# Last retention head's normalisation and the gate tanh moved into the attention output projection, with a new PSUM bank rotation there and a filler matmul in the second layer's first feed-forward product

A Trainium2 kernel in Tile, reviewed for correctness before it was run.

## The reference

~~~python
import jax, jax.numpy as jnp
from jax import lax
import numpy as np
D_MODEL = 1024
BATCH = 1
SEQ = 256
DEPTH = 2
N_META = 16
BLOCK = 128
WINDOW = 128
RET_HEADS = 8
RET_QK_DIM = D_MODEL // 16
RET_V_DIM = D_MODEL // 8
ATT_Q_HEADS = 8
ATT_KV_HEADS = 2
ATT_GROUP = ATT_Q_HEADS // ATT_KV_HEADS
ATT_HEAD_DIM = D_MODEL // 16
ROPE_DIM = ATT_HEAD_DIM // 4
ROPE_THETA = 500000.0
XPOS_THETA = 10000.0
D_FF = 4 * D_MODEL
EPS = 1e-6
NEG_INF = -1e30
RET_QK = RET_HEADS * RET_QK_DIM
RET_V = RET_HEADS * RET_V_DIM
ATT_Q = ATT_Q_HEADS * ATT_HEAD_DIM
ATT_KV = ATT_KV_HEADS * ATT_HEAD_DIM
SPLITS = (RET_QK, RET_QK, RET_V, RET_V, ATT_Q, ATT_KV, ATT_KV, D_MODEL, D_MODEL)
D_IN = sum(SPLITS)
kernel_name = "hybrid_retention_swa_gated_encoder"
def rms_norm(x, g):
    xf = x.astype(jnp.float32)
    y = xf * lax.rsqrt(jnp.mean(xf * xf, axis=-1, keepdims=True) + EPS)
    return (y * g.astype(jnp.float32)).astype(x.dtype)
def rotate(x, pos, theta, rot_dim):
    half = rot_dim // 2
    freqs = jnp.power(jnp.float32(theta), -jnp.arange(0, rot_dim, 2, dtype=jnp.float32) / rot_dim)
    ang = pos.astype(jnp.float32)[:, None] * freqs[None, :]
    cos = jnp.cos(ang)[:, None, :]
    sin = jnp.sin(ang)[:, None, :]
    xf = x.astype(jnp.float32)
    x1, x2 = xf[..., :half], xf[..., half:rot_dim]
    out = jnp.concatenate([x1 * cos - x2 * sin, x2 * cos + x1 * sin, xf[..., rot_dim:]], axis=-1)
    return out.astype(x.dtype)
def retention_dir(q, k, v, log_gamma, include_diag):
    C = q.shape[-2]
    idx = jnp.arange(C, dtype=jnp.float32)
    rel = idx[:, None] - idx[None, :]
    lg = log_gamma[:, None, None]
    mask = (rel >= 0) if include_diag else (rel > 0)
    decay_in = jnp.where(mask[None], jnp.exp(lg * jnp.maximum(rel, 0.0)[None]), 0.0)
    s = jnp.einsum('bhncd,bhnkd->bhnck', q, k) * decay_in[:, None]
    o_in = jnp.einsum('bhnck,bhnke->bhnce', s, v)
    k_dec = k * jnp.exp(lg * (C - 1 - idx)[None, :])[:, None, :, :].transpose(0, 1, 3, 2)
    kv = jnp.einsum('bhncd,bhnce->bhnde', k_dec, v)
    chunk_decay = jnp.exp(log_gamma * C)[:, None, None]
    def step(state, kv_n):
        return state * chunk_decay + kv_n, state
    init = jnp.zeros(kv.shape[:2] + kv.shape[3:], jnp.float32)
    _, s_prev = lax.scan(step, init, jnp.moveaxis(kv, 2, 0))
    s_prev = jnp.moveaxis(s_prev, 0, 2)
    q_dec = q * jnp.exp(lg * (idx + 1.0)[None, :])[:, None, :, :].transpose(0, 1, 3, 2)
    o_x = jnp.einsum('bhncd,bhnde->bhnce', q_dec, s_prev)
    return o_in + o_x
def retention_branch(q, k, v, gate, log_decay, pad):
    B, L = q.shape[:2]
    Lp = L + pad
    nc = Lp // BLOCK
    pos = jnp.arange(L)
    q = rotate(q, pos, XPOS_THETA, RET_QK_DIM) * (RET_QK_DIM ** -0.5)
    k = rotate(k, pos, XPOS_THETA, RET_QK_DIM)
    def chunk(t):
        t = jnp.pad(t.astype(jnp.float32), ((0, 0), (pad, 0), (0, 0), (0, 0)))
        return t.reshape(B, nc, BLOCK, t.shape[2], t.shape[3]).transpose(0, 3, 1, 2, 4)
    qc, kc, vc = chunk(q), chunk(k), chunk(v)
    flip = lambda t: t[:, :, ::-1, ::-1]
    o = retention_dir(qc, kc, vc, log_decay[0], True) + flip(
        retention_dir(flip(qc), flip(kc), flip(vc), log_decay[1], False))
    o = o.transpose(0, 2, 3, 1, 4).reshape(B, Lp, RET_HEADS, RET_V_DIM)[:, pad:]
    mu = jnp.mean(o, axis=-1, keepdims=True)
    var = jnp.mean(jnp.square(o - mu), axis=-1, keepdims=True)
    o = (o - mu) * lax.rsqrt(var + EPS)
    o = o.reshape(B, L, RET_V).astype(gate.dtype)
    return o * jax.nn.silu(gate)
def attention_branch(q, k, v, sink, pad):
    B, L = q.shape[:2]
    Lp = L + pad
    nb = Lp // BLOCK
    pos = jnp.arange(L)
    q = rotate(q, pos, ROPE_THETA, ROPE_DIM)
    k = rotate(k, pos, ROPE_THETA, ROPE_DIM)
    meta_k, meta_v = k[:, :N_META], v[:, :N_META]
    qb = jnp.pad(q, ((0, 0), (pad, 0), (0, 0), (0, 0))).reshape(
        B, nb, BLOCK, ATT_KV_HEADS, ATT_GROUP, ATT_HEAD_DIM)
    ext = ((0, 0), (pad + BLOCK, BLOCK), (0, 0), (0, 0))
    kb = jnp.pad(k, ext).reshape(B, nb + 2, BLOCK, ATT_KV_HEADS, ATT_HEAD_DIM)
    vb = jnp.pad(v, ext).reshape(B, nb + 2, BLOCK, ATT_KV_HEADS, ATT_HEAD_DIM)
    def band(t):
        return jnp.concatenate([t[:, :-2], t[:, 1:-1], t[:, 2:]], axis=2)
    kband, vband = band(kb), band(vb)
    qpos = jnp.arange(nb)[:, None] * BLOCK + jnp.arange(BLOCK)[None, :]
    kpos = (jnp.arange(nb)[:, None] - 1) * BLOCK + jnp.arange(3 * BLOCK)[None, :]
    valid = ((kpos[:, None, :] >= pad + N_META) & (kpos[:, None, :] < Lp)
             & (jnp.abs(qpos[:, :, None] - kpos[:, None, :]) <= WINDOW))
    scale = ATT_HEAD_DIM ** -0.5
    s_band = jnp.einsum('bnqgrd,bnkgd->bngrqk', qb, kband).astype(jnp.float32) * scale
    s_band = jnp.where(valid[None, :, None, None], s_band, NEG_INF)
    s_meta = jnp.einsum('bnqgrd,bmgd->bngrqm', qb, meta_k).astype(jnp.float32) * scale
    s_sink = jnp.broadcast_to(sink.astype(jnp.float32).reshape(1, 1, ATT_KV_HEADS, ATT_GROUP, 1, 1),
                              s_meta.shape[:-1] + (1,))
    p = jax.nn.softmax(jnp.concatenate([s_sink, s_meta, s_band], axis=-1), axis=-1).astype(v.dtype)
    o = (jnp.einsum('bngrqm,bmgd->bnqgrd', p[..., 1:1 + N_META], meta_v)
         + jnp.einsum('bngrqk,bnkgd->bnqgrd', p[..., 1 + N_META:], vband))
    return o.reshape(B, Lp, ATT_Q)[:, pad:]
def setup_inputs(seed: int = 0) -> dict:
    key = jax.random.key(seed)
    ks = jax.random.split(key, 14)
    f = jnp.float32
    nrm = lambda k, shape, s: jax.random.normal(k, shape, f) * s
    heads = np.arange(RET_HEADS)
    base = np.log(-np.log(1.0 - 2.0 ** (-5.0 - heads))).astype(np.float32)
    return {
        "x": nrm(ks[0], (BATCH, SEQ, D_MODEL), 1.0),
        "meta_tokens": nrm(ks[1], (N_META, D_MODEL), 1.0),
        "w_in": nrm(ks[2], (DEPTH, D_MODEL, D_IN), D_MODEL ** -0.5),
        "w_ret_o": nrm(ks[3], (DEPTH, RET_V, D_MODEL), RET_V ** -0.5),
        "w_att_o": nrm(ks[4], (DEPTH, ATT_Q, D_MODEL), ATT_Q ** -0.5),
        "w_mix_o": nrm(ks[5], (DEPTH, D_MODEL, D_MODEL), D_MODEL ** -0.5),
        "w_ff1": nrm(ks[6], (DEPTH, D_MODEL, D_FF), D_MODEL ** -0.5),
        "w_ff2": nrm(ks[7], (DEPTH, D_FF, D_MODEL), D_FF ** -0.5),
        "norm_mix_pre": 1.0 + nrm(ks[8], (DEPTH, D_MODEL), 0.02),
        "norm_mix_post": 1.0 + nrm(ks[9], (DEPTH, D_MODEL), 0.02),
        "norm_ff_pre": 1.0 + nrm(ks[10], (DEPTH, D_MODEL), 0.02),
        "norm_ff_post": 1.0 + nrm(ks[11], (DEPTH, D_MODEL), 0.02),
        "ret_decay": jnp.asarray(base)[None, None, :] + nrm(ks[12], (DEPTH, 2, RET_HEADS), 0.05),
        "attn_sink": nrm(ks[13], (DEPTH, ATT_Q_HEADS), 0.5),
    }
def reference(x, meta_tokens, w_in, w_ret_o, w_att_o, w_mix_o, w_ff1, w_ff2,
              norm_mix_pre, norm_mix_post, norm_ff_pre, norm_ff_post, ret_decay, attn_sink):
    B = x.shape[0]
    h = jnp.concatenate([jnp.broadcast_to(meta_tokens[None].astype(x.dtype), (B, N_META, D_MODEL)), x], axis=1)
    L = h.shape[1]
    pad = (-L) % BLOCK
    for l in range(DEPTH):
        u = rms_norm(h, norm_mix_pre[l])
        proj = u @ w_in[l]
        parts, off = [], 0
        for size in SPLITS:
            parts.append(proj[..., off:off + size])
            off += size
        q_r, k_r, v_r, g_r, q_a, k_a, v_a, gate_r, gate_a = parts
        log_decay = -jnp.exp(ret_decay[l].astype(jnp.float32))
        y_r = retention_branch(q_r.reshape(B, L, RET_HEADS, RET_QK_DIM),
                               k_r.reshape(B, L, RET_HEADS, RET_QK_DIM),
                               v_r.reshape(B, L, RET_HEADS, RET_V_DIM),
                               g_r, log_decay, pad) @ w_ret_o[l]
        y_a = attention_branch(q_a.reshape(B, L, ATT_Q_HEADS, ATT_HEAD_DIM),
                               k_a.reshape(B, L, ATT_KV_HEADS, ATT_HEAD_DIM),
                               v_a.reshape(B, L, ATT_KV_HEADS, ATT_HEAD_DIM),
                               attn_sink[l], pad) @ w_att_o[l]
        mix = (jax.nn.sigmoid(gate_r) * y_r + jax.nn.sigmoid(gate_a) * y_a) @ w_mix_o[l]
        h = h + rms_norm(mix, norm_mix_post[l])
        u = rms_norm(h, norm_ff_pre[l])
        ff = jnp.square(jax.nn.relu(u @ w_ff1[l])) @ w_ff2[l]
        h = h + rms_norm(ff, norm_ff_post[l])
    return h[:, N_META:]
_drawn_inputs = setup_inputs
def setup_inputs(seed=0):
    import zlib
    import numpy as np
    out = dict(_drawn_inputs(seed))
    spreads = {}
    factors = {'norm_ff_pre': 2.819, 'norm_ff_post': 3.083, 'attn_sink': 8.0, 'norm_mix_post': 2.899}
    for name, (base, spread) in spreads.items():
        noise = np.random.default_rng([zlib.crc32(name.encode()), seed]).standard_normal(out[name].shape)
        drawn = base * np.exp(spread * noise) if base else spread * noise
        out[name] = __import__('jax').numpy.asarray(drawn.astype(out[name].dtype))
    for name, factor in factors.items():
        out[name] = (out[name] * factor).astype(out[name].dtype)
    return out
~~~

## The kernel before

This version passed the check below.

Parts that the change does not touch are left out, as marked.

~~~python
from contextlib import ExitStack
import numpy as np
import concourse.bass as bass
import concourse.tile as tile
from concourse import mybir
from concourse._compat import with_exitstack
F32 = mybir.dt.float32
F32R = mybir.dt.float32r
F16 = mybir.dt.float16
BF16 = mybir.dt.bfloat16
AF = mybir.ActivationFunctionType
ALU = mybir.AluOpType
PSUM = bass.MemoryType.PSUM
P = 128
D = 1024
KD = D // P
SEQ = 256
NM = 16
T = SEQ + NM
DEPTH = 2
WIN = 128
FF = 4 * D
KF = FF // P
UNITS = 46 + 4 + 8 + 8 + 32 + 32
TW = 400
ROW = 320
LAG = 4
F = [8, 9, 6, 6, 2, 7, 2, 5, 4]
BEHIND = 4
SUM = 8
LAG0 = 4
WARM = 10
MATS = ["eye", "cen", "o1024", "o128", "blk"]
@with_exitstack
def encoder(ctx: ExitStack, tc: tile.TileContext, order, w, h_in, gains, dec, decm, sink, sinkm, tabs, mats, esel, masks, rel, relm, grow, out):
    nc = tc.nc
    V, A, PE, G = nc.vector, nc.scalar, nc.tensor, nc.gpsimd
    mul, add, sub, mn = ALU.mult, ALU.add, ALU.subtract, ALU.min
    def pool(name, bufs=1, **kw):
        return ctx.enter_context(tc.tile_pool(name=name, bufs=bufs, **kw))
# ... lines 41 to 47 left out
    BANKS = {"a": 3, "s": 2, "t": 2, "o": 1}
    turn = [0]
    ring.tile([P, 48], F32, name="gap", bufs=1)
    def slot(i, name, shape=(KD, T), dt=F32):
        return big.tile([P] + list(shape), dt, tag=f"b{i}", name=name)
# ... lines 53 to 58 left out
    def bank(tag, shape=None):
        t = psum.tile([P, 512], F32, tag=tag, name="ps_" + tag, bufs=BANKS[tag])
# ... lines 61 to 68 left out
        return v
    def wide():
        turn[0] += 1
        return "asatats"[turn[0] % 7]
    def f(t):
        return t.bitcast(F32)
    def stt(o, a, s, b, op0=mul, op1=mul):
        V.scalar_tensor_tensor(out=o, in0=a, scalar=s, in1=b, op0=op0, op1=op1)
    def split(xh, xl, x):
        A.activation(xh, x, AF.Copy)
        V.tensor_tensor(out=xl, in0=x, in1=f(xh), op=sub)
    def load(ap, dt=F32, name=None):
        t = const.tile(list(ap.shape), dt, name=name)
# ... lines 82 to 86 left out
    def fetch(parts=1):
        i = count["load"]
        count["load"] += 1
        raw = ring.tile([P, D], F32, tag="raw", name="raw", bufs=3)
# ... lines 91 to 96 left out
    def unit(*name):
# ... lines 98 to 102 left out
        wh = ring.tile([P, D], F32R, tag="wh", name="wh")
        wl = ring.tile([P, D], F32R, tag="wl", name="wl")
# ... lines 105 to 110 left out
        return wh, wl
    def mm3(ps, ah, al, bh, bl, first=True, last=True):
        PE.matmul(ps, ah, bh, start=first, stop=False)
        PE.matmul(ps, ah, bl, start=False, stop=False)
        return PE.matmul(ps, al, bh, start=False, stop=last)
    deferred = []
    def flush():
        while deferred:
            deferred.pop(0)()
    def product(x, c0, tag, *name):
        wh, wl = unit(*name)
        ps = bank(tag, [T])
        for k in range(KD):
# ... lines 124 to 128 left out
            yield ins, ps
    def proj(x, c0, tag, *name):
        for _, ps in product(x, c0, tag, *name):
            pass
# ... lines 133 to 142 left out
    idle = const.tile([P, P], F32, name="idle")
# ... lines 144 to 153 left out
    def rsqrt(y1, ms, c0):
        y = two.tile([P, T], F32, tag="t1", name="y")
        w2 = two.tile([P, T], F32, tag="t2", name="w2")
# ... lines 157 to 160 left out
    h = const.tile([P, KD, T], F32, name="h")
    g = const.tile([P, DEPTH, 4, KD], F32, name="g")
# ... lines 163 to 180 left out
    eps = const.tile([P, 1], F32, name="eps")
    V.memset(eps, 1e-6)
    def square(src, c0):
        sq = two.tile([P, T], F32, tag="sq", name="sq", bufs=3)
        A.activation(sq[:, c0:], src, AF.Square)
        return sq
    def enter(l, n, c0, update):
        x = [tokens(i, "u" + "hl"[i], at=32 - 16 * l) for i in range(2)]
        ss = one.tile([P, T], F32, tag="ss", name="ss")
        lag = KD if n else LAG0
        def accumulate(k):
            sq = square(h[:, k, c0:], c0)
            if k == 0:
                V.tensor_scalar(out=ss[:, c0:], in0=sq[:, c0:], scalar1=8e-6, scalar2=None, op0=add)
            else:
                V.tensor_tensor(out=ss[:, c0:], in0=ss[:, c0:], in1=sq[:, c0:], op=add)
        for k in range(KD):
            if update:
                update(k)
            gk = g[:, l, n, k:k + 1]
            A.activation(x[0][:, k, c0:], h[:, k, c0:], AF.Copy, scale=gk)
            stt(x[1][:, k, c0:], h[:, k, c0:], gk, f(x[0][:, k, c0:]), op1=sub)
            if k >= lag:
                accumulate(k - lag)
        if update and n == 0:
            for k in range(KD - lag, KD):
                accumulate(k)
        return x, ss, accumulate
    def lead():
        x = [tokens(i, "u" + "hl"[i]) for i in range(2)]
        s8 = slot(7, "s8")
        ss = one.tile([P, T], F32, tag="ss", name="ss")
        ps = [bank("asas"[m], [T]) for m in range(4)]
        behind = {}
        def put(e, method, *args, **kw):
            if e in behind:
                with tc.issue_after(behind[e]):
                    ins = method(*args, **kw)
            else:
                ins = method(*args, **kw)
            behind[e] = ins.ins
        def squares(j):
            put("A", A.activation, s8[:, 2 * j:2 * j + 2], h[:, 2 * j:2 * j + 2], AF.Square)
        def add_squares(j):
            put("V", V.scalar_tensor_tensor, out=s8[:, 0:2], in0=s8[:, 0:2], scalar=4e-6 if j == 1 else 0.0, in1=s8[:, 2 * j:2 * j + 2], op0=add, op1=add)
        for k in range(KD):
            j, c = k // 2, slice(k % 2 * 512, k % 2 * 512 + 512)
            if k % 2 == 0:
                order.append(("lead", j))
                wh = ring.tile([P, D], F32R, tag="wh", name="wh")
                wl = ring.tile([P, D], F32R, tag="wl", name="wl")
            gk = g[:, 0, 0, k:k + 1]
            put("A", A.activation, wh[:, c], leads[j][:, c], AF.Copy)
            put("A", A.activation, x[0][:, k], h[:, k], AF.Copy, scale=gk)
            put("V", V.scalar_tensor_tensor, out=x[1][:, k], in0=h[:, k], scalar=gk, in1=f(x[0][:, k]), op0=mul, op1=sub)
            put("V", V.tensor_tensor, out=wl[:, c], in0=leads[j][:, c], in1=f(wh[:, c]), op=sub)
            if k in (3, 5, 7):
                squares((k - 3) // 2)
            if k in (6, 7):
                add_squares(k - 5)
            for m in range(4):
                o = k % 2 * 512 + m * P
                mm3(ps[m], wh[:, o:o + P], wl[:, o:o + P], x[0][:, k], x[1][:, k], k == 0, k == KD - 1)
        squares(3)
        add_squares(3)
        put("V", V.tensor_tensor, out=ss, in0=s8[:, 0], in1=s8[:, 1], op=add)
        held[len(order)] = [behind["V"]]
        return x, ss, ps
    def leave(l, n, c0, products, init=None):
        yg = slot(4, "yg")
        ss = one.tile([P, T], F32, tag="ss", name="ss2")
        for m, ps in products:
            sq = square(ps[:, c0:], c0)
            A.activation(yg[:, m, c0:], ps[:, c0:], AF.Copy, scale=g[:, l, n, m:m + 1])
            if m == 0 and init is None:
                V.tensor_scalar(out=ss[:, c0:], in0=sq[:, c0:], scalar1=8e-6, scalar2=None, op0=add)
            elif m < KD - 1:
                V.tensor_tensor(out=ss[:, c0:], in0=(init if m == 0 else ss)[:, c0:], in1=sq[:, c0:], op=add)
        y1 = one.tile([P, T], F32, tag="rb", name="y1")
        ms = mean([ss, sq], c0)
        warm(10)
        y, w2, sq = rsqrt(None, ms, c0)
        held[len(order) + 3] = [sq.ins]
        def update(k):
            yk = yg[:, k, c0:]
            if k == 0:
# ... lines 267 to 269 left out
                stt(y1[:, c0:], w2[:, c0:], 3.0, y[:, c0:], op0=sub)
            else:
                stt(yk, yk, -0.5, y1[:, c0:])
                V.tensor_tensor(out=h[:, k, c0:], in0=h[:, k, c0:], in1=yk, op=add)
        return update
    mat = {}
    def zeros(shape, name, dt=F32):
        t = const.tile(shape, dt, name=name)
        nc.gpsimd.memset(f(t) if dt == F32R else t, 0.0)
        return t
    kblk = [zeros([P, 4, 4, 32], f"kblk{i}", F32R) for i in range(3)]
# ... lines 281 to 286 left out
    def late_constants():
# ... lines 288 to 299 left out
        skn = const.tile(list(sk.shape), F32, name="skn")
        skmn = const.tile(list(skm.shape), F32, name="skmn")
# ... lines 302 to 306 left out
    for l in range(DEPTH):
        c0 = 16 * l
        if l == 0:
            u, ss, early = lead()
        else:
            u, ss, _ = enter(l, 0, 0, update)
            early = [proj(u, 0, "asas"[i], "v_r", i) for i in range(4)]
        if l == 0:
            mat_sb = load(mats, name="mats")
            mat.update((n, mat_sb[:, i]) for i, n in enumerate(MATS))
            o128 = one.tile([P, P], F32R, tag="o128", name="o128")
            G.tensor_copy(o128, mat["o128"])
        tab = one.tile([P, 4, T], F32, tag="tab", name="tab")
        nc.sync.dma_start(tab, tabs)
        rb = one.tile([P, T], F32, tag="rb", name="rb")
        *_, sq = rsqrt(rb, mean([ss], 0), 0)
        if l == 0:
            held[len(order) + 2] = [sq.ins]
        early.append(proj(u, 0, "a", "v_r", 4))
        ready = {}
        if l == 0:
            ready[5] = one.tile([P, T], F32, tag="vat", name="vt5")
            V.scalar_tensor_tensor(out=ready[5], in0=proj(u, 0, "t", "v_r", 5), scalar=-0.5, in1=rb, op0=mul, op1=mul)
        def rotated(ps, base, perm, cc):
            sl = slice(cc, T)
            t1 = two.tile([P, T], F32, tag="t1", name="t1")
            t2 = two.tile([P, T], F32, tag="t2", name="t2")
            V.tensor_tensor(out=t1[:, sl], in0=ps[:, sl], in1=tab[:, base + 1, sl], op=mul)
            V.stream_shuffle(t2[:, sl], t1[:, sl], perm)
            V.tensor_tensor(out=t1[:, sl], in0=ps[:, sl], in1=tab[:, base, sl], op=mul)
            V.tensor_tensor(out=t2[:, sl], in0=t1[:, sl], in1=t2[:, sl], op=add)
            return t2
        pads = slot("10a", "pads", (768,))
# ... lines 340 to 343 left out
        vm = one.tile([P, 8, P], F32R, tag="vm", name="vm")
# ... lines 345 to 350 left out
        ka = [one.tile([P, T], F32R, tag=f"ka{i}", name="ka") for i in range(2)]
        halves = slice(0, 64), slice(64, 128)
        qa = slot(8, "qa", (2, 4, T), F32R)
        vat = one.tile([P, T], F32, tag="vat", name="vat")
        tpv = {}
        scaled = []
        def value_r(hh):
            q, m = hh // 4, hh % 4
            if m == 0:
                tpv[q] = bank("s", [4, P]), [bank("t") for _ in range(2)]
            tpm, tps = tpv[q]
            vt = ready.get(hh)
            if vt is None:
                vt = two.tile([P, T], F32, tag="t1", name="vt")
                last = V.scalar_tensor_tensor(out=vt, in0=early.pop(0) if early else proj(u, 0, "a", "v_r", hh), scalar=-0.5, in1=rb, op0=mul, op1=mul)
                scaled.append(last.ins)
            mine = vtm[:, m]
            G.tensor_copy(mine[:, :, 16 * (m % 2):16 * (m % 2) + 16], fourfold(vt[:, 0:16]))
            def centre():
                for c in range(2):
                    PE.matmul(tps[c][:, m * P:(m + 1) * P], vt[:, 16 + c * P:16 + (c + 1) * P], mat["cen"], start=True, stop=True)
                PE.matmul(tpm[:, m], mine, mat["cen"], start=True, stop=True)
                if m == 3:
                    for c in range(2):
# ... lines 375 to 382 left out
        def key_a():
            r = rotated(proj(u, 0, "a", "k_a", 0), 2, XOR8, 0)
            for a in range(2):
                for b in range(2):
# ... lines 387 to 391 left out
        def query_a(t):
            r = rotated(proj(u, c0, "a", "q_a", t), 2, XOR8, c0)
            for a in range(2):
                hi, lo = halves[a], halves[1 - a]
                A.activation(qa[hi, a, t, c0:], r[hi, c0:], AF.Copy, scale=-0.125)
                stt(qa[lo, a, t, c0:], r[hi, c0:], -0.125, f(qa[hi, a, t, c0:]), op1=sub)
            if l == 0:
# ... lines 399 to 402 left out
        for hh in range(5):
            value_r(hh)
        with tc.issue_after(scaled[-1]):
            for i in (2, 3):
                stt(tab[:, i], tab[:, i], -0.5, rb)
        key_a()
        for i in range(3):
            value_r(5 + i)
            query_a(i)
        stt(vat, proj(u, 0, "a", "v_a", 0), -0.5, rb)
        query_a(3)
        with tc.issue_after(scaled[-1]):
            for i in range(2):
                stt(tab[:, i], tab[:, i], -0.5, rb)
        vmp = one.tile([P, P], F32R, tag="vmp", name="vmp")
        for gg in range(2):
            G.tensor_copy(vblk[64 * gg:64 * gg + 64, :, 16 * gg:16 * gg + 16], fourfold(vat[64 * gg:64 * gg + 64, 0:16]))
        tp = bank("t")
        for c in range(2):
            PE.transpose(tp[:, c * P:(c + 1) * P], vat[:, 16 + c * P:16 + (c + 1) * P], mat["eye"])
        PE.transpose(tp[:, 256:384], vblk, mat["eye"])
        for c in range(2):
            V.tensor_copy(va[c], tp[:, c * P:(c + 1) * P].rearrange("p (a b) -> p a b", a=2))
        V.tensor_copy(vmp, tp[:, 256:384])
        for r in odds:
            V.tensor_tensor(out=vmp[r], in0=tp[r, 256:384], in1=f(vmp[r]), op=sub)
        qk = [slot(3 + i, "qk", (2, 4, T), F32R) if i == 0 else slot(9, "qkl", (2, 4, T), F32R) for i in range(2)]
        ao = tokens(5, "ao", (2, 4), 32 - c0)
        ql = slot("10b", "ql", (4, T), F32R), ql1
        nc.gpsimd.memset(f(ql[0][halves[1]]), 0.0)
        gt = slot(4, "gt")
        thr = slot(6, "thr")
        gate = {"g_r": rows(gt), "gate_r": rows(thr)}
        queue = []
        for t in range(4):
# ... lines 438 to 441 left out
        def finish(name, i, ps):
            if name in gate:
                if i == len(gate[name]):
                    gate[name] += half("10b", "tha")
                stt(gate[name][i][:, c0:], ps[:, c0:], -0.5, rb[:, c0:])
            else:
                j, cc = (0, c0) if name == "q_r" else (1, 0)
                r = rotated(ps, 0, XOR16, cc)
                for a in range(2):
# ... lines 451 to 453 left out
                    if j:
                        V.tensor_tensor(out=qk[1][lo, a, i, cc:], in0=r[hi, cc:], in1=f(x), op=sub)
                        G.tensor_copy(kblk[a][:, i, :, 16 * a:16 * a + 16], fourfold(f(qk[1][:, a, i, 0:16])))
                        G.tensor_copy(kblk[2][hi, i, :, 16 * a:16 * a + 16], fourfold(f(x[:, 0:16])))
                    else:
                        A.activation(qk[0][lo, a, i, cc:], r[hi, cc:], AF.Copy)
                        V.tensor_tensor(out=ql[a][hi, i, cc:], in0=r[hi, cc:], in1=f(x), op=sub)
        def fill(n):
            for _ in range(n):
                if not current:
                    if not queue:
                        return
                    name, i = queue.pop(0)
                    cc = 0 if name == "k_r" else c0
                    current.append((name, i, product(u, cc, "a", name, i), [0]))
                name, i, gen, done = current[0]
                ins, ps = next(gen)
                anchor[0] = ins.ins
                done[0] += 1
                if done[0] == KD:
                    list(gen)
                    current.pop()
                    finish(name, i, ps)
        def behind():
            return tc.issue_after(anchor[0])
        def softmax(ps, mk, sn, rs):
            m1 = four.tile([P, 1], F32, tag="m1", name="m1")
            sm = four.tile([P, 1], F32, tag="sm", name="sm")
            ex = two.tile([P, T + 1], F32, tag="tt", name="ex")
            A.activation(ps[:, T:T + 1], sn, AF.Copy)
            V.tensor_tensor_reduce(out=ps[:, :T], in0=ps[:, :T], in1=mk, scale=1.0, scalar=sn, op0=add, op1=mn, accum_out=m1)
            A.activation(ex, ps[:, :T + 1], AF.Exp, scale=-1.0, bias=m1, accum_out=sm)
            V.reciprocal(rs, sm)
            return ex
        fill(F[8])
        if l == 0:
            ps = bank("s")
            for t in range(4):
                PE.matmul(ps[:, :T], qblk[:, t * P:(t + 1) * P], ka0, start=t == 0, stop=t == 3)
            rs = four.tile([P, 1], F32, tag="rs", name="rs")
            ex = softmax(ps, mask[:, 2], skmn[:, l:l + 1], rs)
            V.tensor_scalar(out=pm, in0=ex[:, :T], scalar1=rs, scalar2=None, op0=mul)
            for c in range(4):
                V.tensor_tensor(
                    out=pmblk.rearrange("p (t c g k) -> p t c g k", t=4, c=4, g=2)[:, :, c],
                    in0=mat["blk"].rearrange("p (t g k) -> p t g k", t=4, g=2),
                    in1=pm[:, 0:16].unsqueeze(1).unsqueeze(1).to_broadcast([P, 4, 2, 16]),
                    op=mul,
                )
            tp = bank("t", [2, P])
            for c in range(2):
                PE.transpose(tp[:, c], pm[:, 16 + c * P:16 + (c + 1) * P], mat["eye"])
            V.tensor_copy(pmt.rearrange("p (a b) -> p a b", a=2), tp)
        pmk, pns, pts = {}, {}, {}
        def score(hh):
            t, gg = hh // 2, hh % 2
            if gg == 0:
                pmk[t] = two.tile([P, 2, 4, 32], F32, tag="pmk", name="pmk")
            pns[hh] = []
            for it in range(2):
                ps = bank("s")
                sl = slice(16 + it * P, 16 + (it + 1) * P)
                PE.matmul(ps[:, :T], qa[:, gg, t, sl], ka[gg], start=True, stop=False)
                PE.matmul(ps[:, :T], qa[:, gg, t, sl], kal[:, gg], start=False, stop=True)
                rs = four.tile([P, 1], F32, tag="rs", name="rs")
                ex = softmax(ps, mask[:, it], skn[:, l, hh:hh + 1], rs)
                G.tensor_scalar(out=pmk[t][:, it, :, 16 * gg:16 * gg + 16], in0=fourfold(ex[:, 0:16]), scalar1=rs, scalar2=None, op0=mul)
                pn = four.tile([P, SEQ], F32, tag="sd", name="pn")
                A.activation(pn, ex[:, 16:T], AF.Copy, scale=rs)
                pns[hh].append(pn)
        def turned(hh):
            tp = bank("t", [2, 2, P])
            for it in range(2):
                for c in range(2):
                    PE.transpose(tp[:, c, it], pns[hh][it][:, c * P:(c + 1) * P], mat["eye"])
            pt = four.tile([P, 2, T], F32, tag="pt", name="pt", bufs=3)
            A.activation(pt[:, :, 16:].rearrange("p c (i q) -> p c i q", i=2), tp, AF.Copy)
            if l == 0:
                G.tensor_copy(pt[:, :, 0:16], pmt.rearrange("p (a b) -> p a b", a=2)[:, :, 16 * hh:16 * hh + 16])
            pts[hh] = pt
            if hh % 2:
                t = hh // 2
                tp = bank("t", [T])
                for it in range(2):
                    PE.transpose(tp[:, 16 + it * P:16 + (it + 1) * P], pmk[t][:, it], mat["eye"])
                if l == 0:
                    PE.matmul(tp[:, 0:16], pmblk[:, P * t:P * t + P], es_sb, start=True, stop=True)
                ptm = two.tile([P, T], F32R, tag="tb", name="ptm")
                A.activation(ptm[:, c0:], tp[:, c0:], AF.Copy)
                V.tensor_tensor(out=ptm[lows, c0:], in0=tp[lows, c0:], in1=f(ptm[lows, c0:]), op=sub)
                pmk[t] = ptm
        def attended(t):
            po = bank("o", [T])
            for c in range(2):
                for gg in range(2):
                    PE.matmul(po[halves[gg], c0:], va[c][:, gg], pts[2 * t + gg][:, c, c0:], start=c == 0, stop=False)
            PE.matmul(po[:, c0:], vmp, pmk[t][:, c0:], start=False, stop=True)
            A.activation(ao[:, 0, t, c0:], po[:, c0:], AF.Copy)
            V.tensor_tensor(out=ao[:, 1, t, c0:], in0=po[:, c0:], in1=f(ao[:, 0, t, c0:]), op=sub)
        with behind():
            score(0)
        fill(F[0])
        for hh in range(8):
            with behind():
                if hh < 7:
                    score(hh + 1)
                turned(hh)
            fill(F[1])
            if hh % 2:
                with behind():
                    attended(hh // 2)
            fill(F[2])
        while current or len(queue) > 16:
            fill(1)
        tg = slot(8, "tg")
        A.activation(tg[:, :, c0:], gt[:, :, c0:], AF.Tanh, scale=0.5)
        tc.keep_in_program_order(A.preload_act_table_set("natural_log_exp_and_others"))
        tha = gate["gate_a"] = half("10a", "tha")
        tm = one.tile([P, 4, T], F32R, tag="tab", name="tm")
        def meta(t):
            x = two.tile([P, T], F32, tag="t1", name="tmx")
            A.activation(x[:, c0:], relm_sb[:, 0, c0:], AF.Exp, scale=dem[:, l, 0, t:t + 1])
            if c0 == 0:
                tb = two.tile([P, P], F32, tag="tb", name="tb")
                A.activation(tb[:, :16], relm_sb[:, 1, :16], AF.Exp, scale=dem[:, l, 1, t:t + 1])
                V.tensor_tensor(out=x[:, :16], in0=x[:, :16], in1=tb[:, :16], op=mul)
            ps = bank("s", [T])
            for i, q in enumerate((qk[0][:, 0, t], qk[0][:, 1, t], ql[0][:, t], ql[1][:, t])):
                PE.matmul(ps[:, c0:], kblk[min(i, 2)][:, t], q[:, c0:], start=i == 0, stop=i == 3)
            stt(x[:, c0:], ps[:, c0:], 0.125, x[:, c0:])
            A.activation(tm[:, t, c0:], x[:, c0:], AF.Copy)
            return V.tensor_tensor(out=tm[lows, t, c0:], in0=x[lows, c0:], in1=f(tm[lows, t, c0:]), op=sub)
        sds, pos, pvs = {}, {}, {}
        def similar(hh):
            gg, t = hh % 2, hh // 2
            tt = two.tile([P, TW], F32, tag="tt", name="tt")
            tb = two.tile([P, P], F32, tag="tb", name="tb")
            A.activation(tt[:, 144:], rel_sb[:, 0, 144:], AF.Exp, scale=de[:, l, 0, hh:hh + 1])
            A.activation(tt[:, :144], rel_sb[:, 1, :144], AF.Exp, scale=de[:, l, 1, hh:hh + 1])
            A.activation(tb, rel_sb[:, 1, 144:144 + P], AF.Exp, scale=de[:, l, 1, hh:hh + 1])
            V.tensor_tensor(out=tt[:, 144:144 + P], in0=tt[:, 144:144 + P], in1=tb, op=mul)
            sds[hh] = []
            for c in range(2):
                ps = bank("s")
                sl = slice(16 + c * P, 16 + (c + 1) * P)
                PE.matmul(ps[:, c0:T], qk[1][:, gg, t, sl], qk[0][:, gg, t, c0:], start=True, stop=False)
                PE.matmul(ps[:, c0:T], qk[1][:, gg, t, sl], ql[gg][:, t, c0:], start=False, stop=True)
                sd = four.tile([P, T], F32, tag="sd", name="sd")
                o = c0 + P - P * c
                stt(sd[:, c0:], ps[:, c0:T], 0.125, tt[:, o:o + T - c0])
                sds[hh].append(sd)
        def retained(hh):
            t = hh // 2
            po = pos[hh] = bank("ot"[hh % 2], [T])
            for c in range(2):
                PE.matmul(po[:, c0:], vr[:, c, hh * P:(hh + 1) * P], sds[hh][c][:, c0:], start=c == 0, stop=False)
            PE.matmul(po[:, c0:], vm[:, hh], tm[:, t, c0:], start=False, stop=True)
            sq = square(po[:, c0:], c0)
            pvs[hh] = four.tile([P, 2, T], F32R, tag="pt", name="sqs", bufs=3)
            split(*(pvs[hh][:, i, c0:] for i in range(2)), sq[:, c0:])
        def normed(hh):
            pv = bank("t", [T])
            for i in range(2):
                PE.matmul(pv[:, c0:], o128, pvs[hh][:, i, c0:], start=i == 0, stop=i == 1)
            y = two.tile([P, T], F32, tag="t1", name="vy")
            w2 = two.tile([P, T], F32, tag="t2", name="vw")
            A.activation(y[:, c0:], pv[:, c0:], AF.Ln, bias=eps)
            last = A.activation(y[:, c0:], y[:, c0:], AF.Exp, scale=-0.5)
            newton(w2[:, c0:], pv[:, c0:], 1e-6, y[:, c0:], w2[:, c0:])
            stt(w2[:, c0:], w2[:, c0:], -0.25, gt[:, hh, c0:])
            V.tensor_tensor(out=w2[:, c0:], in0=pos[hh][:, c0:], in1=w2[:, c0:], op=mul)
            split(rh[:, hh, c0:], rl[:, hh, c0:], w2[:, c0:])
            return last
        similar(0)
        fill(F[3])
        with behind():
            ready = meta(0)
        fill(F[4])
        for hh in range(8):
            with behind():
                if hh < 7:
                    similar(hh + 1)
                retained(hh)
            fill(F[7])
            if hh == 0:
                for m in range(KD):
                    with tc.issue_after(ready.ins):
                        stt(gt[:, m, c0:], tg[:, m, c0:], 1.0, gt[:, m, c0:], op0=add)
                rh, rl = tokens(7, "rh", at=32 - c0), tokens(8, "rl", at=32 - c0)
            if hh % 2 and hh < 7:
                with behind():
                    meta((hh + 1) // 2)
            fill(F[6])
            with behind():
                last = normed(hh)
            fill(F[5])
        while queue or current:
            fill(1)
        with tc.issue_after(last.ins):
            A.activation(thr[:, :, c0:], thr[:, :, c0:], AF.Tanh, scale=0.5)
            for x in tha:
                A.activation(x[:, c0:], x[:, c0:], AF.Tanh, scale=0.5)
        tc.keep_in_program_order(A.preload_act_table_set("natural_log_exp_and_others"))
        for m2 in range(4):
            wh, wl = unit("att_o", m2)
            for i in range(2):
                m = 2 * m2 + i
                ps = bank(wide(), [T])
                for k in range(4):
                    sl = slice((4 * i + k) * P, (4 * i + k + 1) * P)
                    mm3(ps[:, c0:], wh[:, sl], wl[:, sl], ao[:, 0, k, c0:], ao[:, 1, k, c0:], k == 0, k == 3)
                stt(tha[m][:, c0:], tha[m][:, c0:], 1.0, ps[:, c0:], op0=add)
        z = tokens(2, "zh", at=32 - c0), tokens(3, "zl", at=32 - c0)
        for m in range(KD):
            ps = proj((rh, rl), c0, wide(), "ret_o", m)
            stt(thr[:, m, c0:], thr[:, m, c0:], 1.0, ps[:, c0:], op0=add)
            V.tensor_tensor(out=tha[m][:, c0:], in0=tha[m][:, c0:], in1=thr[:, m, c0:], op=add)
            A.activation(z[0][:, m, c0:], tha[m][:, c0:], AF.Copy, scale=0.5)
            stt(z[1][:, m, c0:], tha[m][:, c0:], 0.5, f(z[0][:, m, c0:]), op1=sub)
        def mixed():
            pair = [product(z, c0, wide(), "mix", m) for m in range(2)]
            for p in pair:
                for _ in range(KD - 1):
                    next(p)
            for m in range(KD):
                *_, (_, ps) = pair[m] if m < 2 else product(z, c0, wide(), "mix", m)
                yield m, ps
        update = leave(l, 1, c0, mixed())
        u, ss, accumulate = enter(l, 2, c0, update)
        fs, behind = [], []
        def squared(ps, fh, fl):
            t1 = two.tile([P, T], F32, tag="t1", name="ft")
            t2 = two.tile([P, T], F32, tag="t2", name="ft2")
            A.activation(t1[:, c0:], ps[:, c0:], AF.Relu)
            A.activation(t2[:, c0:], t1[:, c0:], AF.Square)
            split(fh, fl, t2[:, c0:])
        for m in range(KF):
            if m % KD == 0:
                a, b = ((5, 7), (8, 9), (6, 10), (2, 3))[m // KD]
                low = [tokens(i, "fl", (4,), 32 - c0) for i in ("10a", "10b")] if b == 10 else [tokens(b, "fl", at=32 - c0)]
                fs.append((rows(tokens(a, "fh", at=32 - c0)), sum(map(rows, low), [])))
            ps = proj(u, c0, wide(), "ff1", m)
            if l == 0 and 0 <= m - SUM < KD:
                accumulate(m - SUM)
            if l == 0 and m == SUM + KD:
                e2 = one.tile([P, T], F32, tag="rb", name="e2")
                A.activation(e2, mean([ss], c0), AF.Square, scale=8e-6 ** 0.5)
            behind.append((ps, fs[-1][0][m % KD][:, c0:], fs[-1][1][m % KD][:, c0:]))
            if len(behind) > BEHIND:
                squared(*behind.pop(0))
        while behind:
            squared(*behind.pop(0))
        if l == 0:
            def ff2():
                for m in range(KD):
                    ps = bank(wide(), [T])
                    for q in range(4):
                        wh, wl = unit("ff2", m, q)
                        for k in range(KD):
                            sl = slice(k * P, (k + 1) * P)
                            mm3(ps[:, c0:], wh[:, sl], wl[:, sl], fs[q][0][k][:, c0:], fs[q][1][k][:, c0:], q == 0 and k == 0, q == 3 and k == KD - 1)
                    yield m, ps
            update = leave(l, 3, c0, ff2(), e2)
    ht = slot(4, "ht", (2, D))
    for i in range(2):
        for j in range(2):
            tp = bank(wide(), [4, P])
            for k in range(4):
                PE.transpose(tp[:, k], h[:, 4 * j + k, NM + i * P:NM + (i + 1) * P], mat["eye"])
            A.activation(ht[:, i, j * 512:(j + 1) * 512].rearrange("p (a b) -> p a b", a=4), tp, AF.Copy)
    yt = slot(0, "yt", (2, D))
    gj = slot(1, "gj", (2, D))
    gr, junk = gj[:, 0], gj[:, 1]
    nc.sync.dma_start(gr, grow)
    hs = const.tile([P, 2], F32, name="hs")
    for i in range(2):
        A.activation(junk, ht[:, i], AF.Square, accum_out=hs[:, i:i + 1])
    V.tensor_scalar(out=hs, in0=hs, scalar1=1.0 / D, scalar2=1e-6, op0=mul, op1=add)
    ex2 = const.tile([P, 2], F32, name="ex2")
    stt(ex2, hs, 1e-6, hs)
    ysum = const.tile([P, 2, 2], F32, name="ysum")
    yr = const.tile([P, 2], F32, name="yr")
    def scaled(i):
        x = four.tile([P, 1], F32, tag="x", name="x")
        y = four.tile([P, 1], F32, tag="y", name="y")
        e, s = ex2[:, i:i + 1], ysum[:, i, 1:2]
        A.activation(y, s, AF.Ln, bias=e, scale=1.0 / D)
        A.activation(y, y, AF.Exp, scale=-0.5)
        stt(x, s, 1.0 / D, e, op1=add)
        V.tensor_scalar(out=x, in0=x, scalar1=y, scalar2=y, op0=mul, op1=mul)
        stt(yr[:, i:i + 1], x, 3.0, y, op0=sub)
    for j in range(2):
        pss = [bank(wide()) for _ in range(2)]
        def half(i, uu, wh, wl):
            for k in range(2):
                kk = 2 * uu + k
                sl = slice(k * 512, (k + 1) * 512)
                tk = slice(NM + i * P, NM + (i + 1) * P)
                xh, xl = (fs[kk // KD][b][kk % KD][:, tk] for b in range(2))
                PE.matmul(pss[i], xh, wh[:, sl], start=kk == 0, stop=False)
                PE.matmul(pss[i], xh, wl[:, sl], start=False, stop=False)
                PE.matmul(pss[i], xl, wh[:, sl], start=False, stop=kk == KF - 1)
        late = []
        for uu in range(KF // 2):
            wu = unit("ff2t", j, uu)
            half(0, uu, *wu)
            if j == 1 and uu >= KF // 2 - 3:
                late.append((uu, wu))
            else:
                half(1, uu, *wu)
        for uu, wu in late:
            half(1, uu, *wu)
        for i in range(2):
            sl = slice(j * 512, (j + 1) * 512)
            A.activation(junk[:, :512], pss[i], AF.Square, accum_out=ysum[:, i, j:j + 1])
            if j == 0:
                stt(ex2[:, i:i + 1], ysum[:, i, 0:1], 1.0 / D, ex2[:, i:i + 1], op1=add)
            else:
                scaled(i)
            stt(yt[:, i, sl], pss[i], -0.5, gr[:, sl])
    for i in range(2):
        for a, b in ((0, 512), (512, 768), (768, 1024)) if i else ((0, 512), (512, 1024)):
            sl = slice(a, b)
            stt(yt[:, i, sl], yt[:, i, sl], yr[:, i:i + 1], ht[:, i, sl], op1=add)
            (nc.scalar if i and a == 512 else nc.sync).dma_start(out[i * P:(i + 1) * P, sl], yt[:, i, sl])
def _shape_constants():
    f4 = np.float32
# ... lines 781 to 811 left out
    esel = np.tile(np.eye(16, dtype=f4), (8, 1))
    key = np.arange(T)
    masks = np.zeros((P, 3, T), f4)
    qpos = np.stack([NM + np.arange(P), NM + P + np.arange(P), np.tile(np.arange(16), 8)], 1)
# ... lines 816 to 820 left out
    r = np.arange(T)[None, :] - np.tile(np.arange(16), 8)[:, None]
    relm = np.stack([np.maximum(r, 0), np.maximum(-r, 0)], 1).astype(np.float16)
    return dict(tabs=tabs, mats=mats, esel=esel, masks=masks, rel=rel, relm=relm)
def _weights(order, w_in, w_ret_o, w_att_o, w_mix_o, w_ff1, w_ff2):
# ... lines 825 to 832 left out
    for l in range(DEPTH):
        names = ["q_r", "k_r", "v_r", "g_r", "q_a", "k_a", "v_a", "gate_r", "gate_a"]
        src = dict(zip(names, np.split(w_in[l], np.cumsum([512, 512, 1024, 1024, 512, 128, 128, 1024]), axis=1)))
        src["q_r"], src["k_r"], src["q_a"] = src["q_r"][:, rp], src["k_r"][:, rp], src["q_a"][:, ap]
        src |= {"ret_o": w_ret_o[l], "mix": w_mix_o[l], "ff1": w_ff1[l]}
        src = {n: tiles(x) for n, x in src.items()}
        src["lead"] = src["v_r"][:4].reshape(4, P, 4, 2, P).transpose(2, 1, 3, 0, 4).reshape(4, P, D)
# ... lines 840 to 844 left out
def kernel(**inputs):
# ... lines 846 to 853 left out
    arrays = {
# ... lines 855 to 857 left out
        "decm": np.tile(np.repeat(dec.reshape(DEPTH, 2, 4, 2).transpose(3, 0, 1, 2), 16, axis=0), (4, 1, 1, 1)),
# ... lines 859 to 864 left out
    args = [nc.dram_tensor("in_w", (DEPTH * UNITS, P, D), F32, kind="ExternalInput").ap()]
    feed = {}
    for n, x in arrays.items():
        x = feed[f"in_{n}"] = np.ascontiguousarray(x)
        args.append(nc.dram_tensor(f"in_{n}", x.shape, mybir.dt.from_np(x.dtype), kind="ExternalInput").ap())
    args.append(nc.dram_tensor("out_0", (SEQ, D), F32, kind="ExternalOutput").ap())
    order = []
    with tile.TileContext(nc) as tc:
        encoder(tc, order, *args)
    feed["in_w"] = _weights(order, a["w_in"], a["w_ret_o"], a["w_att_o"], a["w_mix_o"], a["w_ff1"], a["w_ff2"])
# ... lines 875 to 877 left out
~~~

## The change

The change takes the tail of the retention phase off the critical path. Head 7 keeps its squares in one float32 tile and averages them with a float32 matmul, which skips the hi/lo split. Its normalisation is issued behind the second k-step of the first `att_o` product, and the tanh over the gates is spread over the `att_o` units. `att_o` draws only on banks "a" and "s" so that "t" stays free for head 7, and in layer 1 one extra matmul on constant data follows the fourth `ff1` product.

~~~diff
--- before.py
+++ after.py
@@ -608,14 +608,20 @@
             for c in range(2):
                 PE.matmul(po[:, c0:], vr[:, c, hh * P:(hh + 1) * P], sds[hh][c][:, c0:], start=c == 0, stop=False)
             PE.matmul(po[:, c0:], vm[:, hh], tm[:, t, c0:], start=False, stop=True)
             sq = square(po[:, c0:], c0)
-            pvs[hh] = four.tile([P, 2, T], F32R, tag="pt", name="sqs", bufs=3)
-            split(*(pvs[hh][:, i, c0:] for i in range(2)), sq[:, c0:])
+            if hh == 7:
+                pvs[hh] = sq
+            else:
+                pvs[hh] = four.tile([P, 2, T], F32R, tag="pt", name="sqs", bufs=3)
+                split(*(pvs[hh][:, i, c0:] for i in range(2)), sq[:, c0:])
         def normed(hh):
             pv = bank("t", [T])
-            for i in range(2):
-                PE.matmul(pv[:, c0:], o128, pvs[hh][:, i, c0:], start=i == 0, stop=i == 1)
+            if hh == 7:
+                PE.matmul(pv[:, c0:], mat["o128"], pvs[hh][:, c0:], start=True, stop=True)
+            else:
+                for i in range(2):
+                    PE.matmul(pv[:, c0:], o128, pvs[hh][:, i, c0:], start=i == 0, stop=i == 1)
             y = two.tile([P, T], F32, tag="t1", name="vy")
             w2 = two.tile([P, T], F32, tag="t2", name="vw")
             A.activation(y[:, c0:], pv[:, c0:], AF.Ln, bias=eps)
             last = A.activation(y[:, c0:], y[:, c0:], AF.Exp, scale=-0.5)
@@ -643,27 +649,35 @@
             if hh % 2 and hh < 7:
                 with behind():
                     meta((hh + 1) // 2)
             fill(F[6])
-            with behind():
-                last = normed(hh)
+            if hh < 7:
+                with behind():
+                    normed(hh)
             fill(F[5])
         while queue or current:
             fill(1)
-        with tc.issue_after(last.ins):
-            A.activation(thr[:, :, c0:], thr[:, :, c0:], AF.Tanh, scale=0.5)
-            for x in tha:
-                A.activation(x[:, c0:], x[:, c0:], AF.Tanh, scale=0.5)
-        tc.keep_in_program_order(A.preload_act_table_set("natural_log_exp_and_others"))
+        def gates(ins):
+            with tc.issue_after(ins.ins):
+                last = normed(7)
+            with tc.issue_after(last.ins):
+                for x in tha:
+                    A.activation(x[:, c0:], x[:, c0:], AF.Tanh, scale=0.5)
         for m2 in range(4):
             wh, wl = unit("att_o", m2)
             for i in range(2):
                 m = 2 * m2 + i
-                ps = bank(wide(), [T])
+                ps = bank("asasa"[m % 5], [T])
                 for k in range(4):
                     sl = slice((4 * i + k) * P, (4 * i + k + 1) * P)
-                    mm3(ps[:, c0:], wh[:, sl], wl[:, sl], ao[:, 0, k, c0:], ao[:, 1, k, c0:], k == 0, k == 3)
+                    ins = mm3(ps[:, c0:], wh[:, sl], wl[:, sl], ao[:, 0, k, c0:], ao[:, 1, k, c0:], k == 0, k == 3)
+                    if m == 0 and k == 1:
+                        gates(ins)
                 stt(tha[m][:, c0:], tha[m][:, c0:], 1.0, ps[:, c0:], op0=add)
+            if m2:
+                x = thr[:, (0, 0, 2, 5)[m2]:(0, 2, 5, 8)[m2], c0:]
+                A.activation(x, x, AF.Tanh, scale=0.5)
+        tc.keep_in_program_order(A.preload_act_table_set("natural_log_exp_and_others"))
         z = tokens(2, "zh", at=32 - c0), tokens(3, "zl", at=32 - c0)
         for m in range(KD):
             ps = proj((rh, rl), c0, wide(), "ret_o", m)
             stt(thr[:, m, c0:], thr[:, m, c0:], 1.0, ps[:, c0:], op0=add)
@@ -691,9 +705,13 @@
             if m % KD == 0:
                 a, b = ((5, 7), (8, 9), (6, 10), (2, 3))[m // KD]
                 low = [tokens(i, "fl", (4,), 32 - c0) for i in ("10a", "10b")] if b == 10 else [tokens(b, "fl", at=32 - c0)]
                 fs.append((rows(tokens(a, "fh", at=32 - c0)), sum(map(rows, low), [])))
-            ps = proj(u, c0, wide(), "ff1", m)
+            for ins, ps in product(u, c0, wide(), "ff1", m):
+                pass
+            if l and m == 3:
+                with tc.issue_after(ins.ins):
+                    tc.keep_in_program_order(PE.matmul(bank("o", [T])[:, c0:], idle, mat_sb[:, 0:2].rearrange("p a b -> p (a b)"), start=True, stop=True))
             if l == 0 and 0 <= m - SUM < KD:
                 accumulate(m - SUM)
             if l == 0 and m == SUM + KD:
                 e2 = one.tile([P, T], F32, tag="rb", name="e2")
~~~

## The check

The check is the build for the chip, then a run in the instruction-level simulator with its race detector on. The run must end, and the outputs must be finite and agree with the reference within bounds. The ways it can end:

A. it passes
B. a data race: two accesses to the same memory (SBUF, PSUM or DRAM) that nothing orders, a PSUM bank conflict among them
C. a semaphore race: a wait that different increments can meet, or an increment or clear that is not ordered with a wait and can change what the wait sees
D. deadlock or hang: instructions wait on each other for ever, whether the build finds the cycle, the simulator stops, or the run times out
E. NaN or inf turns up in an output or on the way
F. wrong values: finite, but they differ from the reference by more than the check allows
G. a read of memory that was never written or still holds another tile's data, or an access out of bounds
H. the build refuses the kernel: no space, an operand or instruction that the hardware rules do not allow, or a check of the builder such as low-precision accumulation
I. the chip stops the program with an error

## The review, before the run

**PSUM "t" (2 slots).** `retained(7)` takes `pos[7] = bank("ot"[hh % 2], [T])`, which is "t". It now lives until `normed(7)` inside `gates`.
- Between the two, apart from the first `att_o` tile, only `fill` allocates PSUM, through `product(u, cc, "a", ...)`, and its gate results go straight to `stt`.
- `normed(6)` has been written out in full before `retained(7)`. `pv` of head 7 is therefore the second live "t" tile, and two fit.
- `att_o` avoids "t" through `"asasa"[m % 5]`, giving a s a s a a s a. Each bank is consumed by the `stt` into `tha[m]` before the next m, so at most one is live.

**Accumulation group of `att_o` m=0.** `gates(ins)` issues the `pv` matmul between k=1 and k=2. It writes another bank, so its `start=True` cannot clear the open group's written-bits. The PSUM page of the Trainium skill confines that clear to one bank.

**Changed `wide()` phase.** `att_o` no longer advances `turn`.
- In `ff1`, at most five consecutive tiles are live (`BEHIND` = 4 plus the new one). Any five in the cycle "asatats" hold at most 3 a, 2 s and 2 t, which match `BANKS`.
- At layer 0, m=16, the live tags are s a t a t. Before the change they were a t a t s, so the counts `mean` meets there are unchanged.

**`sq` (3 slots).** `pvs[7] = sq` lives until `normed(7)`. No `square` call comes in between; the next is in `leave`. "pt" loses one user.

**Order of gate work.** The chain is PE k=1 → `pv` → Ln/Exp (`last`) → tanh of `tha` → `stt` on `tha[0]`. Every edge points forward in the code.
- The queue is drained before `gates`, so all eight `tha` rows exist.
- The `thr` slices are 0:2, 2:5 and 5:8, which cover eight rows once each. `ret_o` reads them afterwards.
- The `thr` tanh has no `issue_after`. It may move early and cost table loads, but its data dependencies are tracked.
- The preload still follows every tanh in the code.

**`rh`, `rl`, `gt`.** `normed(7)` writes row 7 before the `ret_o` loop reads it. `gt` is read before `yg` takes slot 4.

**Shapes and dtypes.** `mat["o128"]` and `sq` are both float32, like the existing `mat["cen"]` × `vt` matmul. N is 272 or 256, within one bank. Full float32 squares are at least as accurate as the two-part form.

**Filler matmul.** It runs only in layer 1, where c0 = 16.
- The output is 272 − 16 = 256 columns, and `mat_sb[:, 0:2]` flattens to 2 × 128 = 256.
- `mat_sb` is bound in layer 0 and lives in `const`.
- In the printed lines "o" was last used by `pos[6]`, which ended with `normed(6)`. Nothing reads the result, so no value can leak.
- `keep_in_program_order` on PE adds only edges that agree with the code order. Everything before it on PE depends on earlier code. The live `ff1` tags at that point are t a t s, within limits.

**Replacing `proj` by `product`.** `fill` and `mixed` already use `product` directly. `ps` after the loop is the finished bank, and `ins` carries `.ins` just as `fill` uses it.

**Names.** `last` is now local to `gates`. The outer `x` is read by no closure. `behind` is rebound only after its last call as a function.

**Least trust.** The filler matmul deserves the least. Its writer of `idle` is among the lines left out, and it applies `keep_in_program_order` to PE while four `ff1` results are unread. `idle` appears to be the operand of `warm`, and no later PE work is needed to release "o". The counts show no cycle.

Chances: A 0.88, B 0.01, C 0.01, D 0.04, E 0.01, F 0.01, G 0.02, H 0.02, I 0.00.

Forecast: A

## The result

The version passed the check. It also gave the right result on a Trainium2 chip.

## Which parts matter

Each of these was run through the same check:

- the change without its part at lines 612 to 617 (from `pvs[hh] = four.tile([P, 2, T], F32R, tag="pt", name="sqs", bufs=3)`) of the kernel before: passed the check
- the change without its part at lines 647 to 648 (from `with behind():`) of the kernel before: passed the check
- the change without its part at lines 695 to 695 (from `ps = proj(u, c0, wide(), "ff1", m)`) of the kernel before: passed the check

## Why

**The "t" banks.** `retained(7)` takes `pos[7]` from "t" through `bank("ot"[hh % 2], [T])`, and `BANKS` gives "t" two slots. In the printed lines, everything between there and the call of `gates` that draws PSUM, apart from the first `att_o` tile, goes through `product(u, cc, "a", ...)`. `normed(6)` stands wholly before `retained(7)`, so its `pv` has its reads in earlier code. The `pv` of head 7 is therefore the second "t" tile that must be held at once, and it fits.

The first `att_o` tile must not be a "t" tile. It is first written at k=0, and `gates(ins)` comes after k=1. Its only release is the later `stt(tha[m][:, c0:], tha[m][:, c0:], 1.0, ps[:, c0:], op0=add)`. With `pos[7]` and that tile holding both "t" slots, `pv` inside `gates` would wait. `pos[7]` is freed only by a multiply that needs `pv`. The tile is freed only by an `stt` that needs the tanh issued after `last`, which also needs `pv`. That would be a deadlock (not run). `"asasa"[m % 5]` excludes it, whatever the phase of `wide()`.

**The `att_o` banks.** The order is a s a s a a s a. The `stt` that reads each product waits for the tanh of its `tha` row, but the matmuls do not, so the tensor engine can run ahead. The first five products use exactly three "a" and two "s" slots. m=5 reuses the slot of m=0, whose `stt` stands earlier in the code, so that wait ends.

**The open group.** The `pv` matmul with `start=True` stands in the code where the m=0 group is half accumulated, so it can run there. It lies in a "t" bank and the group in an "a" bank. By the PSUM page of the Trainium skill, the start flag clears written-bits only within its own bank. By that page, sharing the bank would on the chip have cleared the open group's bits, so that the next step could overwrite the partial sum instead of adding to it (not run).

**The held squares.** `pvs[hh] = sq` stays alive until `gates`. No `square` call lies between, and "sq" has three slots. `mat["o128"]` and `sq` are both float32, the pairing already used for `vt` and `mat["cen"]`. The run without this part passed, so the hi/lo form also fits with the later `normed(7)`.

**The gates.** All `tha` rows exist because `while queue or current` drains first. The `thr` slices 0:2, 2:5 and 5:8 cover eight rows once. A gap would leave a row without its tanh and give wrong values (not run).

**The place of `normed(7)`.** The run without the `if hh < 7` part passed. As the code reads, that run performs `normed(7)` in the loop and again in `gates`. The function does not change `pos[7]`, `gt` or the squares, so a second pass rewrites the same `rh` and `rl` rows.

**The filler.** In layer 1, c0 is 16, so the output has 272 − 16 = 256 columns, which matches `mat_sb[:, 0:2]`. Without `l and`, layer 0 would pair 272 columns with 256 (not run). In the printed lines "o" was last used by `pos[6]`, read in `normed(6)`; the bodies of `warm` and `mean`, which `leave` calls in between, are left out. Nothing reads the filler's result. The run without this part passed.

**The phase of `wide()`.** Any five neighbours in "asatats" hold at most 3 a, 2 s and 2 t, which suits `BEHIND` plus the new tile.

**Not settled.** No run leaves out the `gates`, `thr` and "asasa" part alone. The writer of `idle` and the bodies of `mean` and `warm` are in lines left out. Nothing shown says whether any part saves time.

## On a chip

The version also gave the right result on a Trainium2 chip, so for that run the values are not left open; this rests on the reported result. Time is left open: whether the filler or the moved tanh helps is shown by nothing here.

## The review in hindsight

The forecast was right. The deciding steps were the count of "t" tiles across `retained(7)` and `gates`, and the chain `pv` → `last` → tanh of `tha` → `stt`, found to point forward in the code.

One step was loose: "Each bank is consumed by the `stt` into `tha[m]` before the next m, so at most one is live." That holds for the code order only. The first `stt` waits for a tanh behind `last`, while the tensor engine may go on, so up to five tiles can be live. The conclusion survives because a s a s a is exactly three "a" and two "s", and m=5 waits on an `stt` written earlier.

The review also explained the choice of tags only by the freedom of "t". It did not work out that a "t" tile for m=0 would have closed a cycle through `pv`. The filler, which it trusted least, can be left out and the check still passes.

## What to carry to other kernels

When work is moved into the middle of another accumulation, count the PSUM slots held at that point. Follow what releases each one, and make sure the enclosing group's bank does not take the last free slot of the tag that the moved work needs. Check also that the inserted start flag falls in a different bank or in other quadrants, since it clears written-bits over its whole bank in the quadrants it writes. Count live tiles by what the engines may have in flight, not only by the order of the lines.
